# Transformer block with attention, gating, layer norms and product-key expert retrieval

A Trainium2 kernel in raw Bass, and a series of changes to it. Each change is traced through the code, then its result is given.

The kernel streams weight units through two slots, splits each into high and low fp32r parts, and multiplies them on the Tensor engine in three products against activations split the same way. Attention, gated projections and a first layer norm come first, then the expert stage: for 384 of the 640 tokens, top-16 picks per head are turned into a gate matrix, four tokens per group, by matmuls of the one-hot buffers `oh1` and `oh2` into alternating PSUM banks, while early expert activations are computed between the groups. Scalar evacuates the banks into `g_buf` and stores them to `G_s`, and later they are loaded and multiplied with the activations for the output units. Large scratch tensors such as `R`, `W2` and `m1_hi` are reused by phase, and explicit semaphores, many with a starting credit, order every engine and DMA.

## The inputs

The reference program's inputs, by name, type and shape:

~~~text
x_prompt: float32 [1, 512, 2048]
x_sample: float32 [8, 16, 2048]
cache_a_k: float32 [8, 128, 16, 64]
cache_a_v: float32 [8, 128, 16, 64]
cache_b_k: float32 [8, 128, 2, 64]
cache_b_v: float32 [8, 128, 2, 64]
w_in: float32 [2048, 8448]
rel_bias_table: float32 [16, 257]
b_sinks: float32 [16]
w_proj_a: float32 [1024, 2048]
w_proj_b: float32 [1024, 2048]
w_out: float32 [2048, 2048]
ln1_g: float32 [2048]
ln1_b: float32 [2048]
peer_w_query: float32 [2048, 2048]
peer_sub_keys_1: float32 [128, 128]
peer_sub_keys_2: float32 [128, 128]
peer_u: float32 [16384, 2048]
peer_v: float32 [16384, 2048]
ln2_g: float32 [2048]
ln2_b: float32 [2048]
~~~

## The kernel

This version passes the check below. Parts that the changes do not touch are left out, as marked.

~~~python
from contextlib import ExitStack
import numpy as np
import concourse.bass as bass
from concourse import mybir
P = 128
D = 2048
KT_N = D // P
SEQ, DEC_B, DEC_T = 512, 8, 16
T = SEQ + DEC_B * DEC_T
N1 = 2 * P
N2 = T - N1
WAVES = ((0, N1), (N1, N2))
HALF = T // 2
NB = T // P
PAST = 128
HD = 64
PAIRS = 8
PH, TOPK, KEYS = 8, 16, 128
EPS = 1e-5
ALPHA = float(2.0 ** 0.25)
SCALE = HD ** -0.5
NEG = -1e30
EG = 4
GROUPS = KEYS // EG
GT = 32
GBLK = N2 // GT
TAIL = 4
TAIL_PICKS = 3
EARLY = 4
N_EARLY = EG * EARLY
PICKS = PH * TOPK
ROWS = 4
STEP_A_V, STEP_NORM, STEP_B_U, STEP_B_V, STEP_END = (PICKS, 2 * PICKS, 2 * PICKS + ROWS, 3 * PICKS + ROWS,
                                                     4 * PICKS + ROWS)
ROOM_U, ROOM_V, ROOM_MIXED = 7, 6, (6, 5, 5.5, 4.5)
ROOM = (([ROOM_U] * EG + list(ROOM_MIXED) + [ROOM_V] * EG) * EARLY
        + ([ROOM_U] * EG + [ROOM_V] * EG) * (GROUPS - 2 * EARLY))
ROOM = [r - 2 for r in ROOM[:EG]] + ROOM[EG:-3] + [0] * 3
COST, COST_NORM = 2, 12
def deal():
    steps = [[] for _ in ROOM]
    todo = [(n, COST_NORM if n == STEP_NORM else COST) for n in range(STEP_END)
            if not STEP_NORM < n < STEP_B_U]
    scale = sum(ROOM) / sum(c for _, c in todo)
    done, slot, room = 0, 0, ROOM[0]
    for n, c in todo:
        while room < (done + c / 2) * scale:
            slot += 1
            room += ROOM[slot]
# ... lines 50 to 52 left out
STEPS = deal()
STEPS_LAST = max(k for k, s in enumerate(STEPS) if s)
def arrivals(n):
    return n // ROWS + 1 - (n % ROWS == ROWS - 1 and n > STEP_NORM)
N_QKV, N_GATE, N_PROJ, N_OUT, N_QUERY = 34, 32, 16, 16, 16
U_QKV = 0
U_GATE = U_QKV + N_QKV
U_PROJ = U_GATE + N_GATE
U_OUT = U_PROJ + N_PROJ
U_QUERY = U_OUT + N_OUT
U_PEER = U_QUERY + N_QUERY
UNITS = U_PEER + 2 * EG * GROUPS
U_LATE = U_PEER + N_EARLY
HALVES = (slice(0, D // 2), slice(D // 2, D))
ROW_KB, ROW_QA, ROW_QB = 16, 18, 26
class Own:
    def __init__(self, eng, sem, apart):
        self.eng, self.sem, self.apart, self.n, self.off = eng, sem, apart, 0, 0
    def done(self, ins):
        ins.then_inc(self.sem, 1)
        self.n += 1
    def wait(self):
        self.eng.wait_ge(self.sem, self.off + self.n)
    def wait_apart(self):
        self.wait()
        self.eng.sem_inc(self.apart, 1)
    def enter(self, i, per):
        self.start, self.per = self.n, per
        self.off = i * per
    def leave(self, trips):
        assert self.n - self.start == self.per, (self.n - self.start, self.per)
        self.n, self.off = self.start + self.per * trips, 0
def build(nc, x_t, wstream, u_rows, v_rows, cka, cva, ckb, cvb, rext, negs, bp_b, bs_b, sinks, lnp, lnrow, subk, consts, pt_out, y_out, n_out):
    f32, f32r, u32 = mybir.dt.float32, mybir.dt.float32r, mybir.dt.uint32
    ALU, ACT = mybir.AluOpType, mybir.ActivationFunctionType
    AX = mybir.AxisListType
    ds = bass.ds
    with ExitStack() as ctx:
        def dram(name, shape):
            return nc.dram_tensor(name, shape, f32).ap()
        def sb(name, shape, dt=f32):
            return ctx.enter_context(nc.sbuf_tensor(name, shape, dt))
        def sem(name):
            return ctx.enter_context(nc.semaphore(name))
# ... lines 97 to 100 left out
        a_s = dram("early_act", (N_EARLY, P, N2))
        hb_s = dram("block_h", (P, D))
        G_s = dram("gate_matrix", (GBLK, P, KEYS, GT))
        raw = [sb(f"w_raw{s}", [P, D]) for s in range(2)]
        w_hi = [sb(f"w_hi{s}", [P, D], f32r) for s in range(2)]
        w_lo = [sb(f"w_lo{s}", [P, D], f32r) for s in range(2)]
        m1_hi = sb("mv1_hi", [P, KT_N * N1], f32r)
        m1_lo = sb("mv1_lo", [P, KT_N * N1], f32r)
        m2_hi = sb("mv2_hi", [P, KT_N * N2], f32r)
        m2_lo = sb("mv2_lo", [P, KT_N * N2], f32r)
        mv_hi = [m[:, :].rearrange("p (k t) -> p k t", k=KT_N) for m in (m1_hi, m2_hi)]
        mv_lo = [m[:, :].rearrange("p (k t) -> p k t", k=KT_N) for m in (m1_lo, m2_lo)]
        R = sb("work", [P, KT_N * T])
        W2 = sb("work2", [P, 5120])
        rows_own = sb("rows_own", [P, D])
        idx_all = sb("idx_all", [P, 4 * PICKS], u32)
        ln_n = sb("ln_n", [P, 32])
        cst = sb("cst", [P, 4 * P])
        subkt = sb("subkt", [P, 2 * KEYS])
        sinkt = sb("sinkt", [P, 16])
        lnt = sb("lnt", [P, 4 * KT_N])
        small = sb("small", [P, 16])
        ident, ones, iota, bmask = (cst[:, P * i:P * i + P] for i in range(4))
        Rt = R[:, :].rearrange("p (k t) -> p k t", k=KT_N)
        def area(at, n):
            return R[:, at:at + n]
        ck_t, cv_t = area(0, 1024), area(1024, 1024)
        bp_t = area(2048, 1024).rearrange("p (h c) -> p h c", h=2)
        bs_t = area(3072, 288).rearrange("p (h c) -> p h c", h=2)
        q_t, k_t, v_t = area(3360, T), area(4000, T), area(4640, T)
        vn = area(5280, T)
        s_sb = [area(5920, 512), area(6432, 512)]
        pt_sb = [area(6944, 512), area(7456, 512)]
        st_both = area(7968, 2 * P)
        st_sb = [st_both[:, 0:P], st_both[:, P:2 * P]]
        y_t = area(8224, T)
        vn_b, v_b = area(8864, T), area(9504, T)
        mx = [small[:, s:s + 1] for s in range(2)]
        nmax = [small[:, 2 + s:3 + s] for s in range(2)]
        rsum = [small[:, 4 + s:5 + s] for s in range(2)]
        esink = [small[:, 6 + s:7 + s] for s in range(2)]
        rden = [small[:, 8 + s:9 + s] for s in range(2)]
        den = [small[:, 10 + s:11 + s] for s in range(2)]
        ev = [W2[:, T * s:T * s + T] for s in range(2)]
        gate_t = [W2[:, 2 * T * (s + 1):2 * T * (s + 2)] for s in range(2)]
        q_both = W2[:, 2 * T:2 * T + 2 * P].rearrange("p (b h t) -> p b h t", b=DEC_B, h=2)
        x_res = [W2[:, 2 * T + T * s:3 * T + T * s] for s in range(2)]
        lsum = W2[:, 4 * T:5 * T]
        psum = W2[:, 2688:2688 + N2]
        mean_t, rstd_t = W2[:, 0:T], W2[:, T:2 * T]
        sq_t = x_res
        act_t = [W2[:, N2 * s:N2 * s + N2] for s in range(2)]
        pick_t = [W2[:, N2 * (q + 2):N2 * (q + 3)] for q in range(3)]
        oh1 = W2[:, 5 * N2:5 * N2 + 8 * P].rearrange("p (n e) -> p n e", n=8)
        G4 = W2[:, 2 * N2:6 * N2].rearrange("p (b e t) -> p b e t", b=GBLK, e=EG)
        r_acc = R[:, 0:KT_N * N2].rearrange("p (k t) -> p k t", k=KT_N)
        rows_t = [W2[:, 3072:3072 + D], rows_own[:, :], R[:, 8192:8192 + D], R[:, KT_N * N2:KT_N * N2 + D]]
        ww_hi = [m1_hi[:, EG * N2 * z:EG * N2 * (z + 1)].rearrange("p (e t) -> p e t", e=EG) for z in range(2)]
        ww_lo = [m1_lo[:, EG * N2 * z:EG * N2 * (z + 1)].rearrange("p (e t) -> p e t", e=EG) for z in range(2)]
        oh2 = m1_hi[:, 2 * EG * N2:2 * EG * N2 + 8 * P].rearrange("p (n e) -> p n e", n=8)
        gate_n, act_n = [cst[:, 3 * P:4 * P], subkt[:, 0:P]], subkt[:, P:2 * P]
        bn_s, bn_mv, rstd_n = ln_n[:, 0:24].rearrange("p (c s) -> p c s", c=4), ln_n[:, 24:26], ln_n[:, 26:27]
        qe = [area(0, T), area(T, T)]
        sc_sb = [area(1280, T), area(1920, T)]
        sc2 = area(2560, T)
        cand, cand2 = area(3200, 1280), area(4480, 1280)
        val = area(5760, 160).rearrange("p (b s k) -> p b s k", b=NB, s=2)
        idx_f = area(5920, 160).rearrange("p (b s k) -> p b s k", b=NB, s=2)
        pick_g = area(6080, T).rearrange("p (b k) -> p b k", b=NB)
        c_f = [area(6720, 80), area(6800, 80)]
        eq = area(6880, 1280)
        pick_e = [area(8160, T).rearrange("p (b k) -> p b k", b=NB), area(8800, T).rearrange("p (b k) -> p b k", b=NB)]
        idx_u = area(9440, 160).bitcast(u32).rearrange("p (b s k) -> p b s k", b=NB, s=2)
        ci_u = area(9600, 80).bitcast(u32)
        cp_u = [area(9680, 80).bitcast(u32), area(9760, 80).bitcast(u32)]
        psum_g = area(9840, 40)
        top_v = area(9880, 80)
        g_buf = [area(w * GT * KEYS, GT * KEYS).rearrange("p (e t) -> p e t", t=GT) for w in range(2)]
        banks = ctx.enter_context(nc.psum_tensor("banks", [P, 8, 512], f32))
        def acc(s, h):
            return banks[:, 2 * s + h, 0:WAVES[h][1]]
        def cut(ap, h):
            return ap[:, WAVES[h][0]:WAVES[h][0] + WAVES[h][1]]
# ... lines 184 to 189 left out
        def sc_parts(s):
            return banks[:, 4 + 2 * s, :], banks[:, 5 + 2 * s, 0:P]
# ... lines 192 to 204 left out
            sem(n) for n in ("s_full", "s_taken", "nmax_ready", "e_ready", "p_ready"))
        t_full, t_taken, o_full, o_taken, y_stored = (
            sem(n) for n in ("t_full", "t_taken", "o_full", "o_taken", "y_stored"))
        gate_in = [sem(f"gate_in{s}") for s in range(2)]
        sig_done, za_done, z_taken, msum_done = (sem(n) for n in ("sig_done", "za_done", "z_taken", "msum_done"))
        x_in = [sem(f"x_in{s}") for s in range(2)]
        r_done = sem("r_done")
        ln = [{n: sem(f"ln{p}_{n}") for n in ("sum", "centered", "squared", "sq_used", "var", "std", "scaled", "out")}
              for p in range(2)]
        y_out_done = sem("y_out_done")
        lsum_done = sem("lsum_done")
        psum_done = sem("psum_done")
        q_evac, sc_full, sc_taken, topk_done = (sem(n) for n in ("q_evac", "sc_full", "sc_taken", "topk_done"))
        gexp_in, gexp_done, picks_done, picks_full, picks_taken = (
            sem(n) for n in ("gexp_in", "gexp_done", "picks_done", "picks_full", "picks_taken"))
        oh_ready, g_full, g_evac = sem("oh_ready"), sem("g_full"), sem("g_evac")
        act_stored = [sem(f"act_stored{s}") for s in range(2)]
        act_in = [sem(f"act_in{s}") for s in range(2)]
        rows_in = [sem(f"rows_in{s}") for s in range(ROWS)]
        idx_ready, acc_high, rows_used, nat_ready, act_n_ready, act_n_gelu = (
            sem(n) for n in ("idx_ready", "acc_high", "rows_used", "nat_ready", "act_n_ready", "act_n_gelu"))
        hb_taken, hb_stored, n_var, n_std, n_ready, n_stored = (
            sem(n) for n in ("hb_taken", "hb_stored", "n_var", "n_std", "n_ready", "n_stored"))
        g_stored = [sem(f"g_stored{w}") for w in range(2)]
        g4_in, gelu_done, w_prod, wwh_done, w_ready, part_done, out_evac = (
            sem(n) for n in ("g4_in", "gelu_done", "w_prod", "wwh_done", "w_ready", "part_done", "out_evac"))
        dve_own = sem("dve_own")
        dve_apart, pool_apart = sem("dve_apart"), sem("pool_apart")
        HEADS = [(hh, i) for hh in range(2) for i in range(4)] + [(0, "sample"), (1, "sample")]
        NS = len(HEADS)
        def width(mix, i):
            if i == "sample":
                return 2 * P
            return P * (i + 1) if mix == "a" else P * min(i + 1, 2)
        T_USES = {m: ([("v", 0), ("v", 1)] if m == "a" else [])
                  + [("t", t) for t in range(6)] + [("c", 0)] + [("t", t) for t in range(6, NS)]
                  for m in "ab"}
        T_BASE = {"a": 2, "b": 2 + len(T_USES["a"]) * PAIRS}
        STEP_BASE = {"a": 0, "b": NS * PAIRS}
        Q_BASE, Q_PER = {"a": 0, "b": 16 * (3 * PAIRS + 1)}, {"a": 16 * 3, "b": 16}
        BIAS_BASE = {"a": 0, "b": 16 * 2 * PAIRS}
        def t_use(mix, j, what, extra=0):
            return T_BASE[mix] + j * len(T_USES[mix]) + T_USES[mix].index(what) + extra
        block = ctx.enter_context(nc.Block())
        @block.sync
        def _(sp):
            for s in range(2):
                sp.dma_start(raw[s][:, :], wstream[s]).then_inc(raw_full[s], 16)
            with sp.Fori(1, U_LATE // 2) as i:
                for s in range(2):
                    sp.wait_ge(split_done, 2 * i + s - 1)
                    sp.dma_start(raw[s][:, :], wstream[ds(2 * i + s, 1)].rearrange("a p c -> p (a c)")) \
                        .then_inc(raw_full[s], 16)
            for s in range(2):
                sp.wait_ge(split_done, U_LATE - 1 + s)
                for h, half in enumerate(HALVES):
                    sp.dma_start(raw[s][:, half], wstream[U_LATE + s][:, half]).then_inc(raw_half[s][h], 16)
            with sp.Fori(1, (UNITS - U_LATE) // 2) as i:
                for s in range(2):
                    for h, half in enumerate(HALVES):
                        if h == 0:
                            sp.wait_ge(low_first, 2 * i + s - 1)
                        else:
                            sp.wait_ge(split_done, U_LATE - 1 + 2 * i + s)
                        sp.dma_start(raw[s][:, half], wstream[ds(U_LATE + 2 * i + s, 1), :, half].rearrange("a p c -> p (a c)")) \
                            .then_inc(raw_half[s][h], 16)
        @block.gpsimd
        def _(pool):
            def low(s, pair, h):
                part = HALVES[h]
                pool.wait_ge(hi_late, 4 * pair + 2 * s + h + 1)
                pool.tensor_tensor(w_lo[s][:, part], raw[s][:, part], w_hi[s][:, part].bitcast(f32), ALU.subtract) \
                    .then_inc((low_first, split_done)[h], 1)
# ... lines 278 to 286 left out
            def split_next(s, pair):
                pool.wait_ge(unit_done, 2 * pair + s - 1)
                split(s, pair)
# ... lines 290 to 294 left out
            def gather(n):
                pick = n - ROWS if n > STEP_NORM else n
                pool.wait_ge(rows_used, n + 1)
                pool.sem_inc(pool_apart, 1)
                pool.indirect_dma_start(rows_t[n % ROWS], None, (u_rows, v_rows)[pick // PICKS % 2],
                                        bass.IndirectOffsetOnAxis(ap=idx_all[:, pick:pick + 1], axis=0)) \
                    .then_inc(rows_in[n % ROWS], 16)
            def norm_row(z, first):
                pool.wait_ge(rows_used, first + z + 1)
                pool.dma_start(rows_t[z], lnrow[z:z + 1, :].to_broadcast([P, D])).then_inc(rows_in[z], 16)
            def norm_store(blk):
                pool.wait_ge(n_ready, blk + 1)
                pool.dma_start(n_out[blk], rows_t[1]).then_inc(n_stored, 16)
            def block_b():
                pool.wait_ge(rows_used, 2 * PICKS + 3)
                pool.wait_ge(hb_stored, 16)
                pool.dma_start(rows_t[2], hb_s).then_inc(rows_in[2], 16)
# ... lines 312 to 343 left out
            for w in range(2):
                pool.wait_ge(g_stored[w], 16 + 16 * (GBLK // 2))
            gather(ROWS - 1)
            for k in range(len(STEPS)):
# ... lines 348 to 351 left out
        def _(pe):
            for first in (s_taken, t_taken, o_taken):
                pe.sem_inc(first, 1)
            def k_step(s, k, dst, k_first, k_last, phase):
                if phase is not None and k % 2 == 0:
                    pe.wait_ge(mv_ready, KT_N * phase + k + 2)
                for n, (a, b) in enumerate(((w_hi, mv_hi), (w_hi, mv_lo), (w_lo, mv_hi))):
                    for h in range(2):
                        last = pe.matmul(acc(dst, h), a[s][:, P * k:P * k + P], b[h][:, k, :],
                                         start=(k == k_first and n == 0), stop=(k == k_last and n == 2))
                return last
            def unit(s, n, free, phase):
                pe.wait_ge(split_done, n + 1)
                pe.wait_ge(*free)
                for k in range(KT_N):
                    last = k_step(s, k, s, 0, KT_N - 1, phase)
                last.then_inc(unit_done, 1)
# ... lines 369 to 386 left out
            def transpose_p(mix, j, t):
                w = width(mix, HEADS[t][1])
                pe.wait_ge(p_ready, STEP_BASE[mix] + NS * j + t + 1)
                pe.wait_ge(t_taken, 1 + t_use(mix, j, ("t", t)))
                for c in range(w // P):
                    last = pe.transpose(t_bank[:, P * c:P * c + P], s_sb[t % 2][:, P * c:P * c + P], ident)
                last.then_inc(t_full, 1)
# ... lines 394 to 421 left out
            def transpose_v(first, use, src=v_t):
                pe.wait_ge(t_taken, 1 + use)
                for b in (range(4) if first else (4,)):
                    last = pe.transpose(t_bank[:, P * (b % 4):P * (b % 4) + P], src[:, P * b:P * b + P], ident)
                last.then_inc(t_full, 1)
# ... lines 427 to 478 left out
            def layer_norm(q):
                for (src, cols, out) in ln_parts[q]:
                    last = pe.matmul(out(0), ones, psum if q else lsum[:, cols], start=True, stop=True)
                last.then_inc(ln[q]["sum"], 1)
                for k in range(KT_N):
                    pe.wait_ge(ln[q]["squared"], k + 1)
                    for (src, cols, out) in ln_parts[q]:
                        last = pe.matmul(out(1), ones, sq_t[k % 2][:, cols], start=(k == 0), stop=(k == KT_N - 1))
                    last.then_inc(ln[q]["sq_used"], 1)
            pe.wait_ge(lsum_done, 1 + N_OUT)
            layer_norm(0)
            def key_scores(s, c):
# ... lines 491 to 493 left out
                for b in range(NB):
                    out = four[:, P * b:P * b + P] if b < 4 else one
                    last = pe.matmul(out, qe[s][:, P * b:P * b + P], subkt[:, KEYS * s:KEYS * s + KEYS],
                                     start=True, stop=True)
                last.then_inc(sc_full, 1)
            with pe.Fori(0, N_QUERY // 2) as i:
                unit(0, U_QUERY + 2 * i, (q_evac, 2 * i + 1), 3)
                pe.wait_ge(split_done, U_QUERY + 2 * i + 2)
# ... lines 502 to 508 left out
            def act_step(s, k, bank):
                for n, (a, b) in enumerate(((w_hi, mv_hi), (w_hi, mv_lo), (w_lo, mv_hi))):
                    last = pe.matmul(banks[:, bank, 0:N2], a[s][:, P * k:P * k + P], b[1][:, k, :],
                                     start=(k == 0 and n == 0), stop=(k == KT_N - 1 and n == 2))
                if k == KT_N - 1:
                    last.then_inc(unit_done, 1)
                return last
            pe.wait_ge(sc_taken, 2 + N_QUERY)
            pe.wait_ge(q_evac, 2 + N_QUERY)
            def tail_units(lo, hi):
                for n in range(lo, hi):
                    pe.wait_ge(split_done, U_PEER + n + 1)
                    if n >= 2:
                        pe.wait_ge(gelu_done, n - 1)
                    for k in range(KT_N):
                        act_step(n % 2, k, n % 2)
            def natural(blk):
                for k in range(KT_N):
                    for n, part in enumerate((mv_hi, mv_lo)):
                        last = pe.matmul(nat[:, P * k:P * k + P], part[0][:, k, P * blk:P * blk + P].bitcast(f32), ident,
                                         start=(n == 0), stop=(n == 1))
                last.then_inc(nat_ready, 1)
            tail_units(0, TAIL_PICKS)
            pe.wait_ge(picks_done, 1)
# ... lines 533 to 536 left out
            pe.wait_ge(picks_taken, 3)
            natural(1)
            tail_units(TAIL_PICKS, TAIL)
            pe.wait_ge(hb_taken, 1)
            natural(0)
            pe.sem_inc(g_full, 2)
            with pe.Fori(0, GBLK // 2) as i:
                for q in range(2 * GT // 4):
                    for k in (2 * q, 2 * q + 1):
                        s, n = k // KT_N, TAIL + 2 * i + k // KT_N
                        if k % KT_N == 0:
                            pe.wait_ge(split_done, U_PEER + n + 1)
                            pe.wait_ge(gelu_done, n - 1)
                        act_step(s, k % KT_N, s)
                    pe.wait_ge(oh_ready, 16 * i + q + 1)
                    pe.wait_ge(g_evac, 16 * i + q + 1)
                    for t in range(4):
                        n = 4 * (q % 2) + t
                        last = pe.matmul(banks[:, 2 + q % 2, P * t:P * t + P], oh2[:, n, :].bitcast(f32), oh1[:, n, :],
                                         start=True, stop=True)
                    last.then_inc(g_full, 1)
            pe.wait_ge(g_evac, 2 + N2 // 4)
            pe.wait_ge(gelu_done, N_EARLY)
            def out_units(q, first, z):
                def part(v, d, e):
                    for n, (a, b) in enumerate(((w_hi, ww_hi), (w_hi, ww_lo), (w_lo, ww_hi))):
                        at = P * (EG * d + e)
                        last = pe.matmul(banks[:, d, 0:N2], a[v % 2][:, at:at + P], b[z][:, e, :],
                                         start=(e == 0 and n == 0), stop=(e == EG - 1 and n == 2))
                    if e == EG - 1:
                        last.then_inc(unit_done if d == 3 else part_done, 1)
# ... lines 568 to 592 left out
            def late_group(q, first):
# ... lines 594 to 602 left out
                out_units(q, first + EG, 0)
            with pe.Fori(0, EARLY) as i:
                late_group(2 * i, U_PEER + N_EARLY + 12 * i)
                out_units(2 * i + 1, U_PEER + N_EARLY + 12 * i + 2 * EG, 1)
            with pe.Fori(2 * EARLY, GROUPS) as g:
                late_group(g, U_PEER + 8 * g)
            pe.wait_ge(psum_done, KT_N)
# ... lines 610 to 612 left out
        def _(act):
# ... lines 614 to 616 left out
            def copy_high(k):
                for h in range(2):
                    last = act.activation(mv_hi[h][:, k, :], cut(Rt[:, k, :], h), ACT.Copy)
                last.then_inc(mvh_done, 1)
            def evacuate(dst, z):
                for h in range(2):
                    last = act.activation(cut(dst, h), acc(z, h), ACT.Copy)
                return last
# ... lines 625 to 627 left out
                def load(q):
                    act.dma_start(Rt[:, 2 * q:2 * q + 2, :], src[2 * q:2 * q + 2].rearrange("k p t -> p k t")) \
                        .then_inc(mv_in[q], 16)
# ... lines 631 to 655 left out
            def evacuate_qkv(i):
                for s in range(2):
                    act.wait_ge(unit_done, 2 * i + s + 1)
                    act.wait_ge(qkv_stored[s], 16 + 16 * i)
                    evacuate(ev[s], s).then_inc(qkv_evac, 1)
                    act.wait_ge(qkv_evac, 2 * i + s + 3)
                    act.dma_start(pt_out[ds(2 * i + s, 1)].rearrange("a p t -> p (a t)"), ev[s]) \
                        .then_inc(qkv_stored[s], 16)
# ... lines 664 to 671 left out
            def gate_evacuate(n, s, trip):
                act.wait_ge(unit_done, U_GATE + n + 1)
                act.wait_ge(gate_stored[s], 16 + 16 * trip)
                evacuate(ev[s], s).then_inc(gate_evac, 1)
                act.wait_ge(gate_evac, n + 3)
                act.dma_start(g_s[ds(n, 1)].rearrange("a p t -> p (a t)"), ev[s]).then_inc(gate_stored[s], 16)
            def take(mix, j, what):
                kind, t = what
# ... lines 680 to 691 left out
            def attention_pair(mix, j, pair):
                def load(dst, src, into):
                    act.dma_start(dst, src).then_inc(into, 16)
                def row(src, r):
                    return src[ds(r, 1)].rearrange("a p t -> p (a t)")
# ... lines 697 to 727 left out
                act.wait_ge(o_taken, 1 + STEP_BASE[mix] + NS * j + NS)
                act.dma_start(y_s[ds(pair, 1)].rearrange("a p t -> p (a t)"), y_t).then_inc(y_stored, 16)
                gate_evacuate(2 * pair + 1, 1, pair)
            act.sem_inc(gate_evac, 2)
# ... lines 732 to 749 left out
            with act.Fori(0, N_PROJ // 2) as i:
                for s in range(2):
                    m = 2 * i + s
                    act.wait_ge(msum_done, m + 1)
                    act.dma_start(gate_t[s].rearrange("p (a t) -> p a t", a=2),
                                  g_s[ds(2 * m, 2)].rearrange("a p t -> p a t")).then_inc(gate_in[s], 16)
                    act.wait_ge(gate_in[s], 16 * i + 16)
                    act.activation(gate_t[s], gate_t[s], ACT.Sigmoid).then_inc(sig_done, 1)
            act.wait_ge(msum_done, N_PROJ + 2)
            act.wait_ge(unit_done, U_OUT)
            for k in range(KT_N):
                copy_high(k)
            with act.Fori(0, N_OUT // 2) as i:
                for s in range(2):
                    act.wait_ge(r_done, 2 * i + s + 1)
                    act.dma_start(x_res[s], x_t[ds(2 * i + s, 1)].rearrange("a p t -> p (a t)")).then_inc(x_in[s], 16)
            def layer_norm(q, finish):
                for k in range(KT_N):
# ... lines 768 to 781 left out
            def shift_high(k, shift):
                for h in range(2):
                    last = act.activation(mv_hi[h][:, k, :], cut(Rt[:, k, :], h), ACT.Identity, bias=shift)
                last.then_inc(mvh_done, 1)
            layer_norm(0, shift_high)
            act.wait_ge(mv_ready, 4 * KT_N)
            act.sem_inc(sc_taken, 2)
            with act.Fori(0, N_QUERY // 2) as i:
                for s in range(2):
                    c = 2 * i + s
# ... lines 792 to 795 left out
                    four, one = sc_parts(s)
                    act.activation(sc_sb[s][:, 0:512], four, ACT.Copy)
                    act.activation(sc_sb[s][:, 512:T], one, ACT.Copy).then_inc(sc_taken, 1)
            def early_activation(n, s, trip):
                act.wait_ge(unit_done, U_PEER + n + 1)
                act.wait_ge(act_stored[s], 16 * trip)
                act.activation(act_t[s], banks[:, s, 0:N2], ACT.Gelu).then_inc(gelu_done, 1)
                act.wait_ge(gelu_done, n + 1)
                act.dma_start(a_s[ds(n, 1)].rearrange("a p t -> p (a t)"), act_t[s]).then_inc(act_stored[s], 16)
            for n in range(TAIL_PICKS - 2):
                early_activation(n, n % 2, n // 2)
            act.wait_ge(gexp_in, 1)
            flat = pick_g.rearrange("p b k -> p (b k)")
            act.activation(flat, flat, ACT.Exp).then_inc(gexp_done, 1)
            for n in range(TAIL_PICKS - 2, TAIL_PICKS):
                early_activation(n, n % 2, n // 2)
            for q in range(3):
                act.wait_ge(picks_full, q + 1)
                act.activation(pick_t[q], banks[:, 4 + q, 0:N2], ACT.Copy).then_inc(picks_taken, 1)
            act.wait_ge(nat_ready, 1)
            act.activation(rows_own[:, :], nat, ACT.Copy).then_inc(hb_taken, 1)
            act.wait_ge(hb_taken, 1)
            act.dma_start(hb_s, rows_own[:, :]).then_inc(hb_stored, 16)
            for n in range(TAIL_PICKS, TAIL):
                early_activation(n, n % 2, n // 2)
            act.sem_inc(g_evac, 2)
            with act.Fori(0, GBLK // 2) as i:
                for q in range(2 * GT // 4):
                    w, qq = q // 8, q % 8
                    act.wait_ge(g_full, 16 * i + q + 3)
                    if qq == 0:
                        act.wait_ge(g_stored[w], 16 + 16 * i)
                    act.activation(g_buf[w][:, :, 4 * qq:4 * qq + 4],
                                   banks[:, 2 + q % 2, :].rearrange("p (t e) -> p e t", t=4), ACT.Copy).then_inc(g_evac, 1)
                    if qq == 7:
                        act.wait_ge(g_evac, 16 * i + q + 3)
                        act.dma_start(G_s[ds(2 * i + w, 1)].rearrange("a p e t -> p (a e t)"),
                                      g_buf[w].rearrange("p e t -> p (e t)")).then_inc(g_stored[w], 16)
                    if q in (8, 15):
                        early_activation(TAIL + 2 * i + q // 15, q // 15, TAIL // 2 + i)
            for w in range(2):
                act.wait_ge(g_stored[w], 16 + 16 * (GBLK // 2))
                act.wait_ge(act_stored[w], 16 * (N_EARLY // 2))
            def split_high(s, pair, h):
                act.wait_ge(raw_half[s][h], 16 * pair + 16)
                act.activation(w_hi[s][:, HALVES[h]], raw[s][:, HALVES[h]], ACT.Copy).then_inc(hi_late, 1)
            def load_gates(g, q):
                act.wait_ge(w_prod, 1 + 4 * q)
                act.dma_start(G4.rearrange("p b e t -> p b (e t)"),
                              G_s[:, :, ds(EG * g, EG), :].rearrange("b p e t -> p b (e t)")).then_inc(g4_in, 16)
            def high_part(q, e, z, src):
                act.wait_ge(w_prod, 1 + 4 * q + e + 1)
                act.activation(ww_hi[z][:, e, :], src, ACT.Copy).then_inc(wwh_done, 1)
            def load_act(g, q, e, after):
                act.wait_ge(w_ready, after)
                act.dma_start(act_t[e % 2], a_s[ds(EG * g + e, 1)].rearrange("a p t -> p (a t)")) \
                    .then_inc(act_in[e % 2], 16)
            def act_units(g, q, first):
# ... lines 854 to 860 left out
            def out_unit(q, first, v):
                act.wait_ge(part_done, 12 * q + 3 * v + 2)
                split_high(v % 2, (first - U_LATE) // 2 + 1 + v // 2, 0)
                act.wait_ge(unit_done, first + v + 1)
                split_high(v % 2, (first - U_LATE) // 2 + 1 + v // 2, 1)
# ... lines 866 to 869 left out
            def act_n_gelu_pass():
                act.activation(act_n, act_n, ACT.Gelu).then_inc(act_n_gelu, 1)
            def serve(k):
                for n in STEPS[k]:
                    if n == STEP_A_V or n == STEP_B_V:
                        act.wait_ge(act_n_ready, 1 if n == STEP_A_V else 2)
                        act_n_gelu_pass()
# ... lines 877 to 882 left out
            def act_unit(g, q, first, e, k):
# ... lines 884 to 890 left out
                if k < EG:
                    act.activation(r_acc[:, EG * k:EG * k + EG, :], mv_hi[1][:, EG * k:EG * k + EG, :].bitcast(f32), ACT.Copy,
                                   scale=ALPHA).then_inc(acc_high, 1)
            def out_unit(q, first, v, k):
                serve(k)
                if k + 2 < len(STEPS):
                    act.wait_ge(part_done, 12 * q + 3 * v + 2)
                    split_high(v % 2, (first - U_LATE) // 2 + 1 + v // 2, 0)
                    act.wait_ge(unit_done, first + v + 1)
                    split_high(v % 2, (first - U_LATE) // 2 + 1 + v // 2, 1)
# ... lines 901 to 929 left out
            def store_y(k, shift):
                for (src, cols, out) in ln_parts[1]:
                    last = act.activation(src(k), src(k), ACT.Identity, bias=shift)
                last.then_inc(ln[1]["out"], 1)
                act.wait_ge(ln[1]["out"], k + 1)
                for (src, cols, out) in ln_parts[1]:
                    act.dma_start(y_out[k, :, cols], src(k)).then_inc(y_out_done, 16)
# ... lines 937 to 939 left out
        def _(dve):
            own = Own(dve, dve_own, dve_apart)
            dve.sem_inc(lsum_done, 1)
            dve.sem_inc(y_stored, 16)
            def split_low(phase, free=None):
                for k in range(KT_N):
                    dve.wait_ge(mvh_done, KT_N * phase + k + 1)
# ... lines 947 to 954 left out
            def soft_in(mix, j, t):
# ... lines 956 to 975 left out
                if mix == "a":
                    dve.tensor_reduce(nmax[t % 2], buf[:, 0:w], AX.X, ALU.max, negate=True).then_inc(nmax_ready, 1)
                else:
                    own.done(dve.tensor_reduce(mx[t % 2], buf[:, 0:w], AX.X, ALU.max))
# ... lines 980 to 994 left out
            def out_take(mix, j, t, pair):
                hh, i = HEADS[t]
                rows, at = slice(HD * hh, HD * hh + HD), 0 if i == "sample" else P * (i + 1)
                if t == 0:
                    dve.wait_ge(y_stored, 16 + 16 * pair)
                dve.wait_ge(o_full, STEP_BASE[mix] + NS * j + t + 1)
                dve.tensor_copy(y_t[rows, at:at + P], o_bank[rows, 0:P]).then_inc(o_taken, 1)
            dve.wait_ge(const_in, 64)
            own.done(dve.memset(W2[:, 2 * T:2 * T + 2 * P], 0.0))
# ... lines 1004 to 1024 left out
            with dve.Fori(0, N_PROJ // 2) as i:
                for s in range(2):
# ... lines 1027 to 1037 left out
                    dve.wait_ge(z_taken, 2 * m + 4)
                    dve.tensor_tensor(R[:, ds(T * m, T)], ga, gb, ALU.add).then_inc(msum_done, 1)
            split_low(2, r_done)
            own.done(dve.memset(lsum, 0.0))
            with dve.Fori(0, N_OUT // 2) as i:
                for s in range(2):
# ... lines 1044 to 1051 left out
                    dve.wait_ge(r_done, m + 3)
                    dve.tensor_tensor(lsum, lsum, R[:, ds(T * m, T)], ALU.add).then_inc(lsum_done, 1)
            def layer_norm(q, between=None):
                wide = [(cols, [out(z) for z in range(2)]) for (src, cols, out) in ln_parts[q]]
                dve.wait_ge(ln[q]["sum"], 1)
# ... lines 1057 to 1082 left out
            def split_shifted(k):
                dve.wait_ge(mvh_done, KT_N * 3 + k + 1)
                for h in range(2):
                    last = dve.scalar_tensor_tensor(mv_lo[h][:, k, :], cut(Rt[:, k, :], h), lnt[:, KT_N + k:KT_N + k + 1],
                                                    mv_hi[h][:, k, :].bitcast(f32), ALU.add, ALU.subtract)
                last.then_inc(mv_ready, 1)
# ... lines 1089 to 1111 left out
            full = [P, NB, TOPK, TOPK]
            with dve.Fori(0, N_QUERY // 2) as i:
                own.enter(i, 6 + 1 + 3 + 1 + 2 + 6)
                for s in range(2):
                    dve.wait_ge(sc_taken, 2 * i + s + 3)
                    dve.sem_inc(dve_apart, 1)
                    top16(KEYS, lambda b: sc_sb[s][:, P * b:P * b + P], lambda b: sc2[:, P * b:P * b + P],
                          lambda b: val[:, b, s, :], lambda b: idx_u[:, b, s, :]).then_inc(topk_done, 1)
                dve.wait_ge(topk_done, 2 * i + 4)
# ... lines 1121 to 1126 left out
                own.wait()
                dve.tensor_copy(pick_g[:, :, ds(TOPK * i, TOPK)], top_v.rearrange("p (b k) -> p b k", b=NB))
                dve.tensor_scalar(cp_u[0], ci_u, 4, None, ALU.logical_shift_right)
                own.done(dve.tensor_scalar(cp_u[1], ci_u, TOPK - 1, None, ALU.bitwise_and))
                own.wait()
                dve.tensor_copy(c_f[0], cp_u[0])
                own.done(dve.tensor_copy(c_f[1], cp_u[1]))
                own.wait()
                for z in range(2):
                    own.done(dve.tensor_tensor(eq3, c_f[z].unsqueeze(2).to_broadcast([P, NB * TOPK, TOPK]),
                                               iota[:, 0:TOPK].unsqueeze(1).to_broadcast([P, NB * TOPK, TOPK]),
                                               ALU.is_equal))
                    own.wait()
                    own.done(dve.tensor_tensor(eq4, eq4, idx_f[:, :, z, :].unsqueeze(2).to_broadcast(full), ALU.mult))
                    own.wait()
                    own.done(dve.tensor_reduce(pick_e[z][:, :, ds(TOPK * i, TOPK)], eq4, AX.X, ALU.add))
                    own.wait()
                own.leave(N_QUERY // 2)
# ... lines 1145 to 1158 left out
            for b in range(2):
                dve.tensor_copy(gate_n[b], pick_g[:, b, :])
                for z in range(2):
                    at = PICKS * (2 * b + z)
                    last = dve.scalar_tensor_tensor(idx_all[:, at:at + PICKS], pick_e[0][:, b, :], float(KEYS), pick_e[1][:, b, :],
                                                    ALU.mult, ALU.add)
            own.done(last)
            own.wait()
            dve.sem_inc(idx_ready, 1)
            dve.wait_ge(picks_taken, 3)
            dve.wait_ge(hb_stored, 16)
            dve.wait_ge(nat_ready, 2)
            dve.sem_inc(rows_used, ROWS)
            with dve.Fori(0, GBLK // 2) as i:
                for q in range(2 * GT // 4):
                    dve.wait_ge(g_full, 16 * i + q + 1)
                    for t in range(4):
                        n = 4 * (q % 2) + t
                        tok = ds(2 * GT * i + 4 * q + t, 1)
                        dve.tensor_scalar(oh2[:, n, :], iota, pick_t[2][:, tok], None, ALU.is_equal)
                        last = dve.tensor_scalar(oh1[:, n, :], iota, pick_t[1][:, tok], pick_t[0][:, tok],
                                                 ALU.is_equal, ALU.mult)
                    last.then_inc(oh_ready, 1)
            dve.wait_ge(g_full, 2 + N2 // 4)
            dve.wait_ge(nat_ready, 2)
            dve.sem_inc(out_evac, 4)
            dve.sem_inc(w_ready, 2)
            def gather_step(n):
                rows = rows_t[n % ROWS]
                pick = n - ROWS if n > STEP_NORM else n
                dve.wait_ge(rows_in[n % ROWS], 16 * arrivals(n))
                if pick // PICKS % 2 == 0:
                    ins = dve.tensor_tensor_reduce(rows, rows, nat, 1.0, 0.0, ALU.mult, ALU.add, act_n[:, pick % PICKS:pick % PICKS + 1])
                else:
                    dve.wait_ge(rows_used, n + ROWS)
                    ins = dve.scalar_tensor_tensor(nat, rows, act_n[:, pick % PICKS:pick % PICKS + 1], nat, ALU.mult, ALU.add)
                ins.then_inc(rows_used, 1)
            def product(act, e):
                a3 = act.rearrange("p (b t) -> p b t", b=GBLK)
                dve.tensor_tensor(a3, a3, G4[:, :, e, :], ALU.mult).then_inc(w_prod, 1)
            def low_part(q, e, z, act):
                dve.wait_ge(wwh_done, 4 * q + e + 1)
                dve.tensor_tensor(ww_lo[z][:, e, :], act, ww_hi[z][:, e, :].bitcast(f32), ALU.subtract) \
                    .then_inc(w_ready, 1)
            def add_out(q, v, first, sums=False, parts=range(4)):
                for d in parts:
                    dt = 4 * v + d
# ... lines 1206 to 1218 left out
            def weights(blk, n):
                dve.wait_ge(rows_used, n + ROWS)
                dve.sem_inc(act_n_ready, 1)
                own.done(dve.tensor_scalar(nat, nat, ALPHA, None, ALU.mult))
                dve.wait_ge(act_n_gelu, blk + 1)
                own.done(dve.tensor_tensor(act_n, act_n, gate_n[blk], ALU.mult))
                own.wait()
# ... lines 1226 to 1243 left out
            def block_change():
# ... lines 1245 to 1250 left out
                dve.sem_inc(rows_used, ROWS)
            def steps(k, lo=0, hi=None):
                for n in STEPS[k][lo:hi]:
                    if n == STEP_NORM:
# ... lines 1255 to 1262 left out
            def acc_low(e):
                at = slice(EG * e, EG * e + EG)
                dve.wait_ge(acc_high, e + 1)
                own.done(dve.scalar_tensor_tensor(r_acc[:, at, :], mv_lo[1][:, at, :].bitcast(f32), ALPHA, r_acc[:, at, :],
                                                  ALU.mult, ALU.add))
# ... lines 1268 to 1282 left out
            def early_product(i, e):
                dve.wait_ge(act_in[e % 2], 16 * (2 * i + e // 2 + 1))
                product(act_t[e % 2], e)
# ... lines 1286 to 1318 left out
def kernel(**inputs):
# ... lines 1320 to 1327 left out
    def units(w):
        rows, cols = w.shape
        return w.reshape(rows // P, P, cols // P, P).transpose(2, 1, 0, 3).reshape(cols // P, P, rows)
# ... lines 1331 to 1361 left out
    consts = np.concatenate([np.eye(P), np.ones((P, P)), np.tile(np.arange(P), (P, 1)), bmask], 1).astype(f)
    sinks = np.tile(a["b_sinks"][order][None], (P, 1))
# ... lines 1364 to 1368 left out
    for name, arr in (("x_t", x_t), ("wstream", ws), ("u_rows", a["peer_u"]), ("v_rows", a["peer_v"]), ("cka", cka), ("cva", cva), ("ckb", ckb), ("cvb", cvb),
# ... lines 1370 to 1372 left out
        args.append(nc.dram_tensor("in_" + name, arr.shape, _mybir.dt.from_np(arr.dtype), kind="ExternalInput").ap())
    args.append(nc.dram_tensor("out_p", (N_QKV, P, T), _mybir.dt.float32, kind="ExternalOutput").ap())
    args.append(nc.dram_tensor("out_y", (KT_N, P, N2), _mybir.dt.float32, kind="ExternalOutput").ap())
    args.append(nc.dram_tensor("out_n", (2, P, D), _mybir.dt.float32, kind="ExternalOutput").ap())
# ... lines 1377 to 1381 left out
    def heads(lo, n):
        return np.ascontiguousarray(p[lo:lo + n].reshape(n * P, T).T).reshape(T, n * 2, HD)
# ... lines 1384 to 1390 left out
~~~

## The check

Each version is built for the chip and then run in the instruction-level simulator with its race detector on. The run must end, and the outputs must be finite and agree with the reference within bounds. A version can fail by a data race (a PSUM bank conflict among them), a semaphore race, a deadlock, NaN or inf, wrong values, a read of memory that it has not written, or a refusal by the build. The simulator fills memory that was never written with NaN and refuses most reads of bytes that still belong to an earlier tile.

## Change 1, to the kernel above

~~~diff
--- before.py
+++ after.py
@@ -113,6 +113,7 @@
         R = sb("work", [P, KT_N * T])
         W2 = sb("work2", [P, 5120])
         rows_own = sb("rows_own", [P, D])
+        oh_far = sb("oh_far", [P, 4 * KEYS])
         idx_all = sb("idx_all", [P, 4 * PICKS], u32)
         ln_n = sb("ln_n", [P, 32])
         cst = sb("cst", [P, 4 * P])
@@ -217,6 +218,7 @@
         q_evac, sc_full, sc_taken, topk_done = (sem(n) for n in ("q_evac", "sc_full", "sc_taken", "topk_done"))
         gexp_in, gexp_done, picks_done, picks_full, picks_taken = (
             sem(n) for n in ("gexp_in", "gexp_done", "picks_done", "picks_full", "picks_taken"))
+        oh_dist, oh2_ready = sem("oh_dist"), sem("oh2_ready")
         oh_ready, g_full, g_evac = sem("oh_ready"), sem("g_full"), sem("g_evac")
         act_stored = [sem(f"act_stored{s}") for s in range(2)]
         act_in = [sem(f"act_in{s}") for s in range(2)]
@@ -549,6 +551,7 @@
                             pe.wait_ge(gelu_done, n - 1)
                         act_step(s, k % KT_N, s)
                     pe.wait_ge(oh_ready, 16 * i + q + 1)
+                    pe.wait_ge(oh2_ready, 16 * i + q + 1)
                     pe.wait_ge(g_evac, 16 * i + q + 1)
                     for t in range(4):
                         n = 4 * (q % 2) + t
@@ -819,9 +822,20 @@
             for n in range(TAIL_PICKS, TAIL):
                 early_activation(n, n % 2, n // 2)
             act.sem_inc(g_evac, 2)
-            with act.Fori(0, GBLK // 2) as i:
+            def one_hot(i, q):
+                for t in range(4):
+                    last = act.activation(oh_far[:, KEYS * t:KEYS * t + KEYS], iota, ACT.Abs, scale=-1.0,
+                                          bias=pick_t[2][:, ds(2 * GT * i + 4 * q + t, 1)])
+                last.then_inc(oh_dist, 1)
+                act.wait_ge(oh_dist, 16 * i + q + 1)
+                at = 4 * (q % 2)
+                act.activation(oh2[:, at:at + 4, :].rearrange("p t e -> p (t e)"), oh_far[:, :], ACT.Relu, scale=-1.0,
+                               bias=ones[:, 0:1]).then_inc(oh2_ready, 1)
+            def gate_trip(i, final):
                 for q in range(2 * GT // 4):
                     w, qq = q // 8, q % 8
+                    if q < 2 * GT // 4 - 1 or not final:
+                        one_hot(i, q + 1)
                     act.wait_ge(g_full, 16 * i + q + 3)
                     if qq == 0:
                         act.wait_ge(g_stored[w], 16 + 16 * i)
@@ -833,6 +847,11 @@
                                       g_buf[w].rearrange("p e t -> p (e t)")).then_inc(g_stored[w], 16)
                     if q in (8, 15):
                         early_activation(TAIL + 2 * i + q // 15, q // 15, TAIL // 2 + i)
+            act.wait_ge(nat_ready, 2)
+            one_hot(0, 0)
+            with act.Fori(0, GBLK // 2 - 1) as i:
+                gate_trip(i, False)
+            gate_trip(GBLK // 2 - 1, True)
             for w in range(2):
                 act.wait_ge(g_stored[w], 16 + 16 * (GBLK // 2))
                 act.wait_ge(act_stored[w], 16 * (N_EARLY // 2))
@@ -1175,7 +1194,6 @@
                     for t in range(4):
                         n = 4 * (q % 2) + t
                         tok = ds(2 * GT * i + 4 * q + t, 1)
-                        dve.tensor_scalar(oh2[:, n, :], iota, pick_t[2][:, tok], None, ALU.is_equal)
                         last = dve.tensor_scalar(oh1[:, n, :], iota, pick_t[1][:, tok], pick_t[0][:, tok],
                                                  ALU.is_equal, ALU.mult)
                     last.then_inc(oh_ready, 1)
~~~

This change moves the building of `oh2` from a Vector `tensor_scalar` to Scalar `Abs` and `Relu` passes through a new buffer `oh_far`, signalled by `oh_dist` and `oh2_ready`. Two things are to be checked: whether each `Relu` has finished reading `oh_far` before the next `one_hot` call writes it, and whether the matmuls reading a half of `oh2` are complete before `one_hot` rewrites that half.

Each `one_hot` call makes four `Abs` passes into `oh_far`, waits on `oh_dist`, and lets one `Relu` read all 512 columns. On the Scalar queue `one_hot(0, 0)` is followed by `gate_trip` at q = 0, whose first act is `one_hot(i, q + 1)`, so the next activation behind the first `Relu` is an `Abs` into `oh_far` columns 0 to 127. The wait `act.wait_ge(oh_dist, 16 * i + q + 1)` counts only the `Abs` passes, and `act.wait_ge(g_full, 16 * i + q + 3)` comes after this second call.

The Trainium skill's page "ScalarE: Activation LUTs" states that back-to-back ACTIVATEs overlap by about 93 ns, so queue order is not completion. That `Abs` write is unordered against the `Relu` read, which is a data race on `oh_far`.

For `oh2`, `g_full` starts at 2 and group g raises it to g + 3. `one_hot(i, q + 1)` rewrites the half read by group 16i + q - 1, and the preceding iteration has waited for 16i + q + 2, which that group supplies. The halves are guarded.

Verdict: it fails with a data race.

Result: the version failed with a data race.

~~~text
RaceCondition: Single-core race (core 0)
WRITE(oh_far) without proper synchronization with prior op READ(oh_far) which is Activation instruction #1055, but this WRITE is only synchronized with Activation instructions through #1054.
Prior Instruction I-8309 : ACT Activation wait:S[oh_dist]>=1 out=[dt.float32r@mv1_hi_set+3072:[[4096, 128], [1, 512]]] in=[dt.float32@oh_far_set:[[512, 128], [1, 512]], dt.float32@cst_set+128:[[512, 128], [1, 1]], -1, 0] func=ActivationFunctionType.Relu  update:S[oh2_ready]++1
Current Instruction I-8323 : ACT Activation out=[dt.float32@oh_far_set:[[512, 128], [1, 128]]] in=[dt.float32@cst_set+256:[[512, 128], [1, 128]], dt.float32@work2_set:R[Activation_tmp_8321][[5120, 128], [1, 1]], -1, 0] func=ActivationFunctionType.Abs 
~~~

## Change 2, to the kernel above

~~~diff
--- before.py
+++ after.py
@@ -113,6 +113,7 @@
         R = sb("work", [P, KT_N * T])
         W2 = sb("work2", [P, 5120])
         rows_own = sb("rows_own", [P, D])
+        oh_far = sb("oh_far", [P, 4 * KEYS])
         idx_all = sb("idx_all", [P, 4 * PICKS], u32)
         ln_n = sb("ln_n", [P, 32])
         cst = sb("cst", [P, 4 * P])
@@ -217,6 +218,7 @@
         q_evac, sc_full, sc_taken, topk_done = (sem(n) for n in ("q_evac", "sc_full", "sc_taken", "topk_done"))
         gexp_in, gexp_done, picks_done, picks_full, picks_taken = (
             sem(n) for n in ("gexp_in", "gexp_done", "picks_done", "picks_full", "picks_taken"))
+        oh_dist, oh2_ready = sem("oh_dist"), sem("oh2_ready")
         oh_ready, g_full, g_evac = sem("oh_ready"), sem("g_full"), sem("g_evac")
         act_stored = [sem(f"act_stored{s}") for s in range(2)]
         act_in = [sem(f"act_in{s}") for s in range(2)]
@@ -549,6 +551,7 @@
                             pe.wait_ge(gelu_done, n - 1)
                         act_step(s, k % KT_N, s)
                     pe.wait_ge(oh_ready, 16 * i + q + 1)
+                    pe.wait_ge(oh2_ready, 16 * i + q + 1)
                     pe.wait_ge(g_evac, 16 * i + q + 1)
                     for t in range(4):
                         n = 4 * (q % 2) + t
@@ -819,9 +822,22 @@
             for n in range(TAIL_PICKS, TAIL):
                 early_activation(n, n % 2, n // 2)
             act.sem_inc(g_evac, 2)
-            with act.Fori(0, GBLK // 2) as i:
+            def one_hot(i, q):
+                if q:
+                    act.wait_ge(oh2_ready, 16 * i + q)
+                for t in range(4):
+                    last = act.activation(oh_far[:, KEYS * t:KEYS * t + KEYS], iota, ACT.Abs, scale=-1.0,
+                                          bias=pick_t[2][:, ds(2 * GT * i + 4 * q + t, 1)])
+                last.then_inc(oh_dist, 1)
+                act.wait_ge(oh_dist, 16 * i + q + 1)
+                at = 4 * (q % 2)
+                act.activation(oh2[:, at:at + 4, :].rearrange("p t e -> p (t e)"), oh_far[:, :], ACT.Relu, scale=-1.0,
+                               bias=ones[:, 0:1]).then_inc(oh2_ready, 1)
+            def gate_trip(i, final):
                 for q in range(2 * GT // 4):
                     w, qq = q // 8, q % 8
+                    if q < 2 * GT // 4 - 1 or not final:
+                        one_hot(i, q + 1)
                     act.wait_ge(g_full, 16 * i + q + 3)
                     if qq == 0:
                         act.wait_ge(g_stored[w], 16 + 16 * i)
@@ -833,6 +849,11 @@
                                       g_buf[w].rearrange("p e t -> p (e t)")).then_inc(g_stored[w], 16)
                     if q in (8, 15):
                         early_activation(TAIL + 2 * i + q // 15, q // 15, TAIL // 2 + i)
+            act.wait_ge(nat_ready, 2)
+            one_hot(0, 0)
+            with act.Fori(0, GBLK // 2 - 1) as i:
+                gate_trip(i, False)
+            gate_trip(GBLK // 2 - 1, True)
             for w in range(2):
                 act.wait_ge(g_stored[w], 16 + 16 * (GBLK // 2))
                 act.wait_ge(act_stored[w], 16 * (N_EARLY // 2))
~~~

This change adds a Scalar `one_hot` that fills `oh2` through `oh_far`, while the Vector `tensor_scalar` that writes `oh2` stays in place. Two things are to be checked: whether the Vector and Scalar writes to the same half of `oh2` are ordered against each other, and whether each `Abs` write to `oh_far` follows the previous `Relu` read of it.

Group 0 of `oh2` now has two writers. Vector runs `dve.tensor_scalar(oh2[:, n, :], iota, pick_t[2][:, tok], None, ALU.is_equal)` for n = 0 to 3 behind `dve.wait_ge(g_full, 16 * i + q + 1)`, which asks for 1 where `pe.sem_inc(g_full, 2)` has put 2. Scalar's `one_hot(0, 0)` runs behind `act.wait_ge(nat_ready, 2)`, and its `Relu` into `oh2[:, at:at + 4, :]` waits for `oh_dist` 1, which Scalar's own `Abs` supplies. Vector also waits for `nat_ready` 2 before its loop, so the same event releases both.

Vector reports through `oh_ready` to the Tensor engine. That reaches Scalar as `g_full` 3, awaited only after `one_hot(0, 0)` and `one_hot(0, 1)`. The two writes of the same columns are unordered, a data race. For integer picks both formulas give the same ones and zeros; the check's rule is what breaks.

For `oh_far`, a call with q of 1 or more opens with `act.wait_ge(oh2_ready, 16 * i + q)`, the count the previous `Relu` produces. That reuse is ordered.

Verdict: it fails with a data race.

Result: the version failed with a data race.

~~~text
RaceCondition: Single-core race (core 0)
WRITE(mv1_hi) without proper synchronization with prior op WRITE(mv1_hi) which is DVE instruction #2069, but this WRITE is only synchronized with DVE instructions through #2060.
Prior Instruction I-12239 : DVE TensorScalarPtr out=[dt.float32r@mv1_hi_set+3200:[[4096, 128], [1, 128]]] in=[dt.float32@cst_set+256:[[512, 128], [1, 128]], dt.float32@work2_set:R[DVE_tmp_12244][[5120, 128], [1, 1]]] op0=AluOpType.is_equal reverse0=False op1=AluOpType.bypass reverse1=False apply_transpose=False is_tensor_scalar_addr=False is_scalar_tensor_tensor=False is_tensor_tensor_scan=False negate_second_output=False 
[cut]
~~~

## Change 3, to the kernel above

~~~diff
--- before.py
+++ after.py
@@ -113,6 +113,7 @@
         R = sb("work", [P, KT_N * T])
         W2 = sb("work2", [P, 5120])
         rows_own = sb("rows_own", [P, D])
+        oh_far = sb("oh_far", [P, 4 * KEYS])
         idx_all = sb("idx_all", [P, 4 * PICKS], u32)
         ln_n = sb("ln_n", [P, 32])
         cst = sb("cst", [P, 4 * P])
@@ -217,6 +218,7 @@
         q_evac, sc_full, sc_taken, topk_done = (sem(n) for n in ("q_evac", "sc_full", "sc_taken", "topk_done"))
         gexp_in, gexp_done, picks_done, picks_full, picks_taken = (
             sem(n) for n in ("gexp_in", "gexp_done", "picks_done", "picks_full", "picks_taken"))
+        oh_dist, oh2_ready = sem("oh_dist"), sem("oh2_ready")
         oh_ready, g_full, g_evac = sem("oh_ready"), sem("g_full"), sem("g_evac")
         act_stored = [sem(f"act_stored{s}") for s in range(2)]
         act_in = [sem(f"act_in{s}") for s in range(2)]
@@ -549,6 +551,7 @@
                             pe.wait_ge(gelu_done, n - 1)
                         act_step(s, k % KT_N, s)
                     pe.wait_ge(oh_ready, 16 * i + q + 1)
+                    pe.wait_ge(oh2_ready, 16 * i + q + 1)
                     pe.wait_ge(g_evac, 16 * i + q + 1)
                     for t in range(4):
                         n = 4 * (q % 2) + t
@@ -819,9 +822,22 @@
             for n in range(TAIL_PICKS, TAIL):
                 early_activation(n, n % 2, n // 2)
             act.sem_inc(g_evac, 2)
-            with act.Fori(0, GBLK // 2) as i:
+            def one_hot(i, q):
+                if q:
+                    act.wait_ge(oh2_ready, 16 * i + q)
+                for t in range(4):
+                    last = act.activation(oh_far[:, KEYS * t:KEYS * t + KEYS], iota, ACT.Abs, scale=-1.0,
+                                          bias=pick_t[2][:, ds(2 * GT * i + 4 * q + t, 1)])
+                last.then_inc(oh_dist, 1)
+                act.wait_ge(oh_dist, 16 * i + q + 1)
+                at = 4 * (q % 2)
+                act.activation(oh2[:, at:at + 4, :].rearrange("p t e -> p (t e)"), oh_far[:, :], ACT.Relu, scale=-1.0,
+                               bias=ones[:, 0:1]).then_inc(oh2_ready, 1)
+            def gate_trip(i, final):
                 for q in range(2 * GT // 4):
                     w, qq = q // 8, q % 8
+                    if q < 2 * GT // 4 - 1 or not final:
+                        one_hot(i, q + 1)
                     act.wait_ge(g_full, 16 * i + q + 3)
                     if qq == 0:
                         act.wait_ge(g_stored[w], 16 + 16 * i)
@@ -833,6 +849,11 @@
                                       g_buf[w].rearrange("p e t -> p (e t)")).then_inc(g_stored[w], 16)
                     if q in (8, 15):
                         early_activation(TAIL + 2 * i + q // 15, q // 15, TAIL // 2 + i)
+            act.wait_ge(nat_ready, 2)
+            one_hot(0, 0)
+            with act.Fori(0, GBLK // 2 - 1) as i:
+                gate_trip(i, False)
+            gate_trip(GBLK // 2 - 1, True)
             for w in range(2):
                 act.wait_ge(g_stored[w], 16 + 16 * (GBLK // 2))
                 act.wait_ge(act_stored[w], 16 * (N_EARLY // 2))
@@ -1175,7 +1196,6 @@
                     for t in range(4):
                         n = 4 * (q % 2) + t
                         tok = ds(2 * GT * i + 4 * q + t, 1)
-                        dve.tensor_scalar(oh2[:, n, :], iota, pick_t[2][:, tok], None, ALU.is_equal)
                         last = dve.tensor_scalar(oh1[:, n, :], iota, pick_t[1][:, tok], pick_t[0][:, tok],
                                                  ALU.is_equal, ALU.mult)
                     last.then_inc(oh_ready, 1)
~~~

This change moves the building of `oh2` from Vector to a Scalar `one_hot` through `oh_far`, with waits on `oh_dist` and `oh2_ready`. Two things are to be checked: whether the `g_full` waits keep `one_hot` from rewriting a half of `oh2` that matmuls still read, and whether the `oh2_ready` counts order every reuse of `oh_far` across the trips of `gate_trip`.

There are 6 trips of 16 groups, and group g = 16i + q uses half g % 2. `pe.sem_inc(g_full, 2)` and the increment on each group's fourth matmul make the count g + 3 after group g. Iteration q calls `one_hot(i, q + 1)`, which rewrites the half read by group g - 1. The iteration before it waited for g + 2, also when q = 0 follows q = 15 of the previous trip. The Trainium skill's page "TensorE: Matmul & The Clock Gate" states that matmuls complete in program order, so all four reads are over. The first writes follow `act.wait_ge(nat_ready, 2)`: both `natural` calls have then read `mv_hi[0]`, whose columns `oh2` takes, and `picks_taken` 3 preceded them. For an integer pick, `Relu` of 1 minus `Abs` of pick minus `iota` is 1 on the equal column and 0 elsewhere, as `is_equal` gave.

The `Relu` of group g lifts `oh2_ready` to g + 1. The call for group g waits for g before its first `Abs`, so the previous `Relu` has read `oh_far`; the call with q = 16 waits for 16i + 16. Only `one_hot(0, 0)`, the first user, skips it. The calls total 1 + 5 * 16 + 15 = 96, equal to the last `pe.wait_ge(oh2_ready, 16 * i + q + 1)`, and each such wait puts the `Relu` ahead of its matmuls.

Verdict: it passes the check.

Result: the version passed the check.

## Change 4, to the kernel above

~~~diff
--- before.py
+++ after.py
@@ -113,6 +113,7 @@
         R = sb("work", [P, KT_N * T])
         W2 = sb("work2", [P, 5120])
         rows_own = sb("rows_own", [P, D])
+        oh_far = sb("oh_far", [P, 4 * KEYS])
         idx_all = sb("idx_all", [P, 4 * PICKS], u32)
         ln_n = sb("ln_n", [P, 32])
         cst = sb("cst", [P, 4 * P])
@@ -1175,7 +1176,6 @@
                     for t in range(4):
                         n = 4 * (q % 2) + t
                         tok = ds(2 * GT * i + 4 * q + t, 1)
-                        dve.tensor_scalar(oh2[:, n, :], iota, pick_t[2][:, tok], None, ALU.is_equal)
                         last = dve.tensor_scalar(oh1[:, n, :], iota, pick_t[1][:, tok], pick_t[0][:, tok],
                                                  ALU.is_equal, ALU.mult)
                     last.then_inc(oh_ready, 1)
~~~

This change allocates a buffer `oh_far` and removes the Vector `tensor_scalar` that writes `oh2`. Two things are to be checked: whether `oh2` holds the one-hot rows of `pick_t[2]` when the matmuls into `banks` read it, and whether `oh_far` fits in SBUF beside the other buffers.

`oh2` is `m1_hi[:, 2 * EG * N2:2 * EG * N2 + 8 * P]`, columns 3072 to 4095. These are the columns that `shift_high` filled as `mv_hi[0][:, k, :]` for k = 12 to 15, 256 each, with the high parts of normalised activations. The deleted instruction overwrote them group by group with the comparison of `iota` and `pick_t[2]`.

The increment `last.then_inc(oh_ready, 1)` hangs on the `oh1` pass, which stays, so all 96 groups still run. Each matmul sums over the 128 picks on the partitions, with `oh2` choosing the second key. It now multiplies `oh1` by old activations, the same ones for every group of a half. The words are finite, so no NaN arises, but the gates copied to `G_s`, loaded into `G4` and multiplied in `product` are wrong, and so are the 384 tokens of `y_out`.

`oh_far` takes 2 KiB per partition. The printed `sb` lines come to about 203.5 KiB with it, under the roughly 208 KiB that the Trainium skill's page "SBUF — State Buffer" gives as usable. The buffer fits; the values are wrong.

Verdict: it gives wrong values.

Result: the version gave wrong values.

~~~text
output 0 (1, 512, 2048): relative error 9.976e-01 (under 2e-2 is asked for); farthest at (0, 166, 6): 0.8976678252220154 for -5.025860786437988
output 1 (8, 16, 2048): relative error 1.458e-06 (under 2e-2 is asked for); farthest at (7, 2, 77): 4.190560340881348 for 4.190570831298828
output 2 (1, 512, 16, 64): relative error 4.413e-07 (under 2e-2 is asked for); farthest at (0, 87, 14, 59): -2.2907986640930176 for -2.290801525115967
output 3 (1, 512, 16, 64): relative error 4.422e-07 (under 2e-2 is asked for); farthest at (0, 445, 7, 19): -1.1815358400344849 for -1.1815378665924072
output 4 (1, 128, 2, 64): relative error 4.412e-07 (under 2e-2 is asked for); farthest at (0, 49, 0, 3): -0.4263521730899811 for -0.4263497591018677
[cut]
~~~
